# A change to a kernel

A Trainium2 kernel in Tile. Each change is traced through the code before it is run; then its result is given, and at the end why.

## The inputs

From the reference program:

~~~python
D_MODEL = 1024
BATCH = 1
SEQ = 256
DEPTH = 1
N_MEM = 256
EPS = 1e-6
S5_WIDTH = D_MODEL // 2
S5_GROUP = 16
S5_GROUPS = S5_WIDTH // S5_GROUP
S5_STATE = 64
DT_MIN = 1e-3
DT_MAX = 1e-1
M_WIDTH = D_MODEL // 2
M_HEADS = 4
M_HEAD_DIM = M_WIDTH // M_HEADS
M_CONV = 4
M_CHUNK = 128
X_HEADS = 4
X_HEAD_DIM = D_MODEL // X_HEADS
D_FF = ((8 * D_MODEL // 3 + 255) // 256) * 256
FFN_CONV = 3
IN_WIDTHS = (S5_WIDTH, M_WIDTH, M_WIDTH, M_WIDTH, M_WIDTH, M_HEADS, M_HEADS, 2 * D_MODEL)
IN_WIDTH = sum(IN_WIDTHS)
DEPTH_2 = 2
Q_BLOCK = 128
LN_EPS = 1e-5
RMS_EPS = 1e-5
N_BUCKETS = 32
MAX_DISTANCE = 2048
N_BIAS_COLS = 16
A_HEADS = 4
A_QK = 64
A_V = 128
B_PAIRS = ((128, 1), (512, 4), (2048, 16))
B_HEADS = 4
B_DIM = 64
C_HEADS = 8
C_KV_GROUPS = 2
C_DIM = 64
CMP_LEN = 32
CMP_STRIDE = 16
CMP_HIDDEN = 256
SLC_BLOCK = 64
SLC_TOP_N = 16
SLC_Q_CHUNK = 32
WIN_SIZE = 512
D_HEADS = 8
D_Q_LORA = 384
D_KV_LORA = 256
D_NOPE = 64
D_ROPE = 32
D_V = 64
ROPE_THETA = 10000.0
CONV_W = 3
def setup_inputs(seed=0):
    out = dict(first_inputs(seed))
    for name, value in second_inputs(seed + 1).items():
        if name != "x":
            out[name + "_2"] = value
    return out
def setup_inputs(seed=0):
    import zlib
    import numpy as np
    out = dict(_drawn_inputs(seed))
    spreads = {}
    factors = {'s5_lam_re': 64.0,
     's5_lam_im': 41.72,
     's5_b_re': 60.504,
     's5_b_im': 59.528,
     's5_c_re': 58.384,
     's5_c_im': 59.496,
     's5_log_dt': 43.184,
     's5_b_glu': 8.0,
     'm_conv_b': 8.0,
     'm_b_i': 8.0,
     'm_norm_g': 4.997,
     'b_gate': 8.0,
     'x_norm_g': 8.0,
     'mem_norm_g': 8.0,
     'f_norm_g': 3.629,
     'f_conv_b': 7.372,
     'ev_lambda_2': 3.395,
     'ev_subln_2': 8.0,
     'od_cmp_pe_2': 8.0,
     'od_q_norm_2': 8.0,
     'od_kv_norm_2': 8.0,
     'ffn_conv_b_2': 8.0}
    for name, (base, spread) in spreads.items():
        noise = np.random.default_rng([zlib.crc32(name.encode()), seed]).standard_normal(out[name].shape)
        drawn = base * np.exp(spread * noise) if base else spread * noise
        out[name] = jnp.asarray(drawn.astype(out[name].dtype))
    for name, factor in factors.items():
        out[name] = (out[name] * factor).astype(out[name].dtype)
    return out
~~~

## The kernel

This version passes the check below. Parts that the changes do not touch are left out, as marked.

~~~python
import itertools
import math
from contextlib import ExitStack
import numpy as np
import concourse.bacc as bacc
import concourse.bass as bass
import concourse.tile as tile
from concourse import mybir
from concourse.bass_utils import run_bass_kernel_spmd
F32 = mybir.dt.float32
F32R = mybir.dt.float32r
AF = mybir.ActivationFunctionType
ALU = mybir.AluOpType
AX = mybir.AxisListType
PSUM = bass.MemoryType.PSUM
DRAM = bass.MemoryType.DRAM
P = 128
S = 256
D = 1024
NEG = -1.0e30
E32 = float(np.float32(math.e))
ECOR = math.e / E32 - 1.0
DFF = 2816
NFF = DFF // P
ALPHA = 4.0 ** 0.25
LAM_INIT = 0.8 - 0.6 * math.exp(-0.3 * 0)
MAGIC = 12582912.0
WPRI = 300
NRAW = 7
NRMS = 12
ORDER = ("kv0 ks w0 q w1 c0 tm c1 ckv kr CS0 CS1 CO0 kn CS2 CO1 CS3 CO2 kd CO3 cq uk uv uq DS0 DS1 DO0 DS2 DO1 DS3 "
         "DO2 DO3").split()
EORDER = ("aq av keep AS0 AS1 AO0 AO1 bq0 bq1 bq2 BS0 bv1 BS1 an bv0 bv2 BO0 BO1").split()
RA = 4
RG = 3
NROD = 7
WXB = 2
LPRI = 600
def bucket(dist):
    n = np.maximum(dist, 0)
    nf = np.maximum(n, 1).astype(np.float32)
    large = 16 + (np.log(nf / np.float32(16)) / np.float32(math.log(2048 / 16)) * np.float32(16)).astype(np.int32)
    return np.where(n < 16, n, np.minimum(large, 31))
def column_orders():
# ... lines 45 to 72 left out
    o["ev_fm"], o["ev_tm"] = fm, tm
    up = []
    for n in range(NFF):
        up += r(n * 128, 128) + r(DFF + n * 128, 128)
    o["ff_up"] = up
    return o
def chunked(w, C, cols=None, rows=None):
    w = np.asarray(w)
    if rows is not None:
        w = w[rows]
    if cols is not None:
        w = w[:, cols]
    K, N = w.shape
    kt = K // P
    return np.ascontiguousarray(
        w.reshape(kt, P, N // C, C).transpose(2, 1, 0, 3).reshape(N // C, P, kt * C))
def fcol(v):
    v = np.asarray(v).reshape(-1)
    return np.ascontiguousarray(v.reshape(-1, P).T)
def fcols(m):
    m = np.asarray(m)
    t, n = m.shape
    return np.ascontiguousarray(m.reshape(t, n // P, P).transpose(2, 1, 0).reshape(P, -1))
class Pack:
    def __init__(self):
        self.parts, self.off, self.n = [], {}, 0
    def add(self, name, arr):
        arr = np.asarray(arr)
        full = np.zeros((P, arr.shape[1]), np.float32)
        full[: arr.shape[0]] = arr
        self.off[name] = (self.n, arr.shape[1])
        self.n += arr.shape[1]
        self.parts.append(full)
    def array(self):
        return np.ascontiguousarray(np.concatenate(self.parts, axis=1))
def host_arrays(i):
    g = {k: np.asarray(v) for k, v in i.items()}
    o = column_orders()
    A = {}
# ... lines 112 to 155 left out
    pk.add("m_bif", np.tile(np.concatenate([g["m_b_i"][0], g["m_b_f"][0]])[None], (P, 1)))
# ... lines 157 to 167 left out
    pk.add("lam", np.tile(g["ev_lambda_2"].reshape(1, 256), (P, 1)))
# ... lines 169 to 176 left out
    ps = Pack()
# ... lines 178 to 192 left out
    one = np.ones((64, S), np.float32)
# ... lines 194 to 219 left out
    for h in range(4):
        for p in range(3):
            sel[1 + p, 8 + h * 3 + p] = 1.0
            tcols.append(4 + 4 * p + h)
    A["btab"] = np.ascontiguousarray(np.concatenate(
        [np.concatenate([g["rel_bias_2"][:, tcols], sel], axis=0), oh], axis=1))
    return A, (pk.off, ps.off, po.off, pe_.off)
def program(tc, nc, a, offs, dump=lambda n, t: None):
    with ExitStack() as ctx:
        _program(ctx, tc, nc, a, offs, dump)
def _program(ctx, tc, nc, a, offs, dump):
    V, ACT, G, PE = nc.vector, nc.scalar, nc.gpsimd, nc.tensor
    off_c, off_s, off_o, off_e = offs
    pool = lambda st, name, bufs, **k: st.enter_context(tc.tile_pool(name=name, bufs=bufs, **k))
# ... lines 234 to 246 left out
    def T(pl, shape, tag, dt=F32, **k):
        cnt[0] += 1
        return pl.tile(list(shape), dt, tag=tag, name="%s_%d" % (tag, cnt[0]), **k)
    mult, add, sub = ALU.mult, ALU.add, ALU.subtract
    stt = V.scalar_tensor_tensor
    tt = V.tensor_tensor
# ... lines 253 to 257 left out
    C = {k: consts[:, o:o + n] for k, (o, n) in off_c.items()}
# ... lines 259 to 264 left out
    G.memset(zero, 0.0)
    ebase = T(cp, [P, 16], "ebase")
    G.memset(ebase, E32)
    def bc(ap, shape):
        return ap.to_broadcast(list(shape))
    def pexp(x, shape, tag):
        n = shape[-1]
        assert len(shape) == 2
        r = T(sm, shape, tag)
        G.tensor_tensor(r, ebase[:shape[0], :n], x, op=ALU.pow)
        c = T(sm, shape, tag + "c")
        ts(c, x, ECOR, 1.0, op0=mult, op1=add)
        tt(r, r, c, op=mult)
        return r
    def wload(name, i, c0=0, c1=None):
        src = a[name][i]
        src = src[:, c0:src.shape[-1] if c1 is None else c1]
        n = src.shape[-1]
        with tc.high_priority(WPRI):
            raw = T(wr, [P, n], "raw")
            nc.sync.dma_start(raw, src)
            hi, lo = [T(next(wp[s]), [P, n], s, F32R) for s in ("hi", "lo")]
            ACT.copy(hi, raw)
            tt(lo, raw, hi, op=sub)
        return hi, lo
    def fm_mm(ps, w, kt, cw, c0, xh, xl, start=True, stop=True, skip=False):
        hi, lo = w
        for k in range(kt):
            o = k * cw + c0
            mm(ps, hi[:, o:o + P], xh[:, k, :], start=start and k == 0, stop=False, skip_group_check=skip)
            mm(ps, hi[:, o:o + P], xl[:, k, :], start=False, stop=False, skip_group_check=skip)
            mm(ps, lo[:, o:o + P], xh[:, k, :], start=False, stop=stop and k == kt - 1, skip_group_check=skip)
    def tm_mm(ps, w, ks, cw, tok, xh, xl, start=True, stop=True, skip=False):
        hi, lo = w
        t = slice(tok * P, tok * P + P)
        for j, k in enumerate(ks):
            wsl = slice(j * cw, (j + 1) * cw)
            mm(ps, xh[:, k, t], hi[:, wsl], start=start and j == 0, stop=False, skip_group_check=skip)
            mm(ps, xh[:, k, t], lo[:, wsl], start=False, stop=False, skip_group_check=skip)
            mm(ps, xl[:, k, t], hi[:, wsl], start=False, stop=stop and j == len(ks) - 1, skip_group_check=skip)
    class Two:
        def __init__(self, *tiles):
            self.tiles = tiles
        def __getitem__(self, ix):
            return self.tiles[ix[1]][ix[0], ix[2]]
    def gemm_pairs(name, pairs, kt, xh, xl, evac, cw=P, single=None, raw=None, join=False, ahead=None, ring=None,
                   joint=None):
        for j, pr in enumerate(pairs):
            early_ = 0 if raw is None else min(2, raw["tiles"])
            apart = early_ == 1 or (single is not None and j == len(pairs) - 1)
            if early_ == 2:
                rps = raw["banks"](2)
                for n in range(2):
                    fm_mm(rps[n], wload(name, 2 * pr + n), kt, P, 0, raw["h"], raw["l"])
                evac(j, raw["fix"](rps))
                continue
            pl_, tag_ = next(ring) if ring and not apart else (pg, "g")
            ps = T(pl_, [P, 2, S], tag_) if not apart else None
            for n in range(2):
                nt = 2 * pr + n
                per = cw // P
                if n < early_:
                    rps = raw["banks"](1)
                    fm_mm(rps[0], wload(name, nt), kt, P, 0, raw["h"], raw["l"])
                    continue
                if nt % per == 0:
                    segs = [(k, min(8, kt - k)) for k in range(0, kt, 8)]
                    if ahead:
                        segs, ws = ahead.pop(0)
                    else:
                        ws = [wload(name, nt // per, k * cw, (k + m) * cw) for k, m in segs]
                if early_:
                    pn = T(pa, [P, S], "a")
                else:
                    pn = T(pg, [P, S], "g") if apart else ps[:, n, :]
                for (k, m), w in zip(segs, ws):
                    fm_mm(pn, w, m, cw, (nt % per) * P, xh[:, k:], xl[:, k:],
                          start=k == 0 and (apart or not join or n == 0), stop=k + m == kt, skip=join)
                if apart and not early_:
                    single(nt, pn)
            if early_:
                evac(j, Two(raw["fix"](rps)[:, 0, :], pn))
            elif not apart:
                evac(j, ps)
    def fm_joint(ps, w, ks, X, first, last):
        hi, lo = w
        f2 = ps.rearrange("p a s -> p (a s)")
        for j, k in enumerate(ks):
            o = slice(j * P, j * P + P)
            mm(f2, hi[:, o], X[:, k].rearrange("p a s -> p (a s)"), start=first and j == 0, stop=False,
               skip_group_check=True)
            mm(ps[:, 0, :], lo[:, o], X[:, k, 0, :], start=False, stop=last and j == len(ks) - 1,
               skip_group_check=True)
    def gemm_joint(name, kt, X, joint, single, ring):
        xh, xl = X[:, :, 0, :], X[:, :, 1, :]
        for nt in range(8):
            segs = [range(k, min(k + 8, kt)) for k in range(0, kt, 8)]
            if nt == 7:
                pn = T(pg, [P, S], "g")
            else:
                pl_, tag_ = next(ring)
                pn = T(pl_, [P, 2, S], tag_)
            for ks in segs:
                w = wload(name, nt, ks[0] * P, (ks[-1] + 1) * P)
                if nt == 7:
                    fm_mm(pn, w, len(ks), P, 0, xh[:, ks[0]:], xl[:, ks[0]:], start=ks[0] == 0, stop=ks[-1] + 1 == kt)
                else:
                    fm_joint(pn, w, ks, X, ks[0] == 0, ks[-1] + 1 == kt)
            (single if nt == 7 else joint)(nt, pn)
    def gemm32(name, pairs, kt, x32, evac, cw=256):
        for j, pr in enumerate(pairs):
            ps = T(pg, [P, 2, S], "g")
            with tc.high_priority(WPRI):
                raw = T(wr, [P, kt * cw], "raw")
                nc.sync.dma_start(raw, a[name][pr])
            for n in range(2):
                for k in range(kt):
                    o = k * cw + n * P
                    mm(ps[:, n, :], raw[:, o:o + P], x32[:, k, :], start=k == 0, stop=k == kt - 1)
            evac(j, ps)
    def gemm_tm(name, ch, xh, xl, evac, cw=256):
        for j, c in enumerate(ch):
            if cw == 256:
# ... lines 388 to 392 left out
            for k0 in range(0, 8, step):
                k1 = min(8, k0 + step)
                w = wload(name, c, cw * k0, cw * k1)
                for t in range(2):
                    tm_mm(pt[t], w, range(k0, k1), cw, t, xh, xl,
                          start=k0 == 0 and (t == 0 or cw > 256), stop=k1 == 8, skip=cw == 256)
            evac(j, ps if cw == 256 else pt)
    def col_sums(st, groups):
        total = sum(len(lst) for lst in groups)
        seen = 0
        todo = [list(g) for g in groups]
        while any(todo):
            for c, lst in enumerate(todo):
                if not lst:
                    continue
                p = lst.pop(0)
                seen += 1
                for b in range(2):
                    mm(st[:, 2 * c + b:2 * c + b + 1], p[:, b * P:(b + 1) * P], ones[:, 0:1],
                       start=seen == 1 and b == 0, stop=seen == total and b == 1, skip_group_check=True)
    def pair_sums(pieces, st, col):
        for b in range(2):
            lst = [(p, n) for p, w in pieces for n in range(w)]
            for k, (p, n) in enumerate(lst):
                mm(st[:, col + b:col + b + 1], p[:, n, b * P:(b + 1) * P], ones[:, 0:1],
                   start=k == 0, stop=k == len(lst) - 1)
    def tiles(x, kt):
        n = kt - 2 if kt > 4 else 0
        out = [x[:, k:k + 2, :] for k in range(0, n, 2)]
        return out, [x[:, k, :] for k in range(n, kt)]
    def folded(pairs, singles):
        if not pairs:
            return list(singles)
        acc = T(tp, [P, 2, S], "sqa", bufs=2)
        G.tensor_tensor(acc, pairs[0], pairs[1], op=add)
        for p in pairs[2:]:
            tt(acc, acc, p, op=add)
        one = acc[:, 0, :]
        tt(one, one, acc[:, 1, :], op=add)
        for p in singles[:-1]:
            tt(one, one, p, op=add)
        return [one, singles[-1]]
    def squares(x, kt):
        pairs, singles = tiles(x, kt)
        o1, o2 = [], []
        for p in pairs:
            sq = T(tp, [P, 2, S], "sq", bufs=3)
            act(sq, p, AF.Square)
            o1.append(sq)
        for p in singles:
            sq = T(tp, [P, S], "sq1", bufs=2)
            act(sq, p, AF.Square)
            o2.append(sq)
        return o1, o2
    def row_bcast(cols, at=None):
        rb = T(*(at or (pm,)), [P, len(cols) * P], "g" if at else "m")
        for j, c in enumerate(cols):
            mm(rb[:, j * P:(j + 1) * P], bc(c, [P, P]), ident, start=True, stop=True)
        return rb
    def rstd_cols(st, n, d, eps, tag):
        ms = T(sm, [P, n], tag + "ms")
        act(ms, st, AF.Copy, scale=1.0 / d, bias=eps)
        r = T(sm, [P, n], tag + "r")
        G.tensor_tensor(r, ms, mhalf[:, :n], op=ALU.pow)
        return r
    def rms_cols(x, kt, eps, at=None):
        st = T(*(at or (pm,)), [P, 2], "g" if at else "m")
        col_sums(st, [folded(*squares(x, kt))])
        return rstd_cols(st, 2, kt * P, eps, "rms")
    def split(src, h, l, scale=None):
        if scale is None:
            ACT.copy(h, src)
            tt(l, src, h, op=sub)
        else:
            act(h, src, AF.Copy, scale=scale)
            stt(l, src, scale, h, op0=mult, op1=sub)
    def half(v, tag):
        h = T(cp, list(v.shape), tag)
        ts(h, v, 0.5, None, op0=mult)
        return h
    def raw_scaled(x, g, b, n):
        uh, ul = T(hp, [P, 8, n], "xh", F32R), T(hp, [P, 8, n], "xl", F32R)
        with tc.high_priority(LPRI):
            for c, v in zip(range(S, n), (g, b)):
                split(v, uh[:, :, c], ul[:, :, c])
            for k in range(8):
                act(uh[:, k, 0:S], x[:, k, :], AF.Copy, scale=g[:, k:k + 1])
                stt(ul[:, k, 0:S], x[:, k, :], g[:, k:k + 1], uh[:, k, 0:S], op0=mult, op1=sub)
        return dict(h=uh, l=ul, n=n)
    def rms_split(x, kt, g, eps, h, l, pl):
        with tc.high_priority(LPRI):
            r = rms_cols(x, kt, eps)
        raw = raw_scaled(x, g, None, S)
        with tc.high_priority(LPRI):
            rb = row_bcast([r[:, 0:1], r[:, 1:2]])
            rs = T(tp, [P, S], "rs")
            ACT.copy(rs, rb)
            for k in range(kt):
                t = T(tp, [P, S], "sq", bufs=3)
                stt(t, x[:, k, :], g[:, k:k + 1], rs, op0=mult, op1=mult)
                split(t, h[:, k, :], l[:, k, :])
        places = iter([(pa, "a")] * 4 + [(pg, "g")] * 3)
        def banks(n):
            raw["tiles"] -= n
            pl_, tag = next(places)
            ps = T(pl_, [P, 2, S], tag)
            return [ps[:, j, :] for j in range(n)]
        def fix(rps):
            f = T(pl, [P, 2, S], "fx", bufs=2)
            for n in range(2):
                tt(f[:, n, :], rps[n], rs, op=mult)
            return f
        raw.update(fix=fix, banks=banks, tiles=NRMS)
        return raw
    def rms_defer(x, kt, g, eps, h, l, at=None):
        for k in range(kt):
            act(h[:, k, :], x[:, k, :], AF.Copy, scale=g[:, k:k + 1])
            stt(l[:, k, :], x[:, k, :], g[:, k:k + 1], h[:, k, :], op0=mult, op1=sub)
        r = rms_cols(x, kt, eps, at)
        rb = row_bcast([r[:, 0:1], r[:, 1:2]], at)
        rs = T(tp, [P, S], "rs")
        ACT.copy(rs, rb)
        return rs, r
    def back(v):
        return v.rearrange("p (t s) -> p t s", t=2)[:, :, ::-1]
    def halves(v):
        return v.rearrange("p (t s) -> p t s", t=2)
    def back2(v):
        return v.rearrange("p a (t s) -> p a t s", t=2)[:, :, :, ::-1]
    def halves2(v):
        return v.rearrange("p a (t s) -> p a t s", t=2)
    def bc2(rs):
        return bc(rs[:, None, :], [P, 2, S])
    def act_split():
        return T(hp, [P, 8, S], "xh", F32R), T(hp, [P, 8, S], "xl", F32R)
    def ffn(norm, up, dn, cw, cb, both, evac):
        with tc.tile_pool(name="ff%d" % cnt[0], bufs=1) as fp:
            h, l = T(fp, [P, 8, S], "nh", F32R), T(fp, [P, 8, S], "nl", F32R)
            raw = norm(h, l, fp)
            mx = T(fp, [P, NFF, 2, S], "mx", F32R)
            mh, ml = mx[:, :, 0, :], mx[:, :, 1, :]
            def conv(ps, col):
                y = T(fp, [P, S], "cv", bufs=4)
                act(y, ps, AF.Identity, bias=cb[:, col:col + 1], scale=cw[:, 3 * col + 2:3 * col + 3])
                stt(y[:, 1:], ps[:, :S - 1], cw[:, 3 * col + 1:3 * col + 2], y[:, 1:], op0=mult, op1=add)
                stt(y[:, 2:], ps[:, :S - 2], cw[:, 3 * col:3 * col + 1], y[:, 2:], op0=mult, op1=add)
                return y
            def ev(n, ps):
                if both:
                    ya = conv(ps[:, 0, :], n)
                    yb = conv(ps[:, 1, :], NFF + n)
                    ge = T(fp, [P, S], "ge", bufs=2)
                    act(ge, ya, AF.Gelu_apprx_tanh)
                    tt(ge, ge, yb, op=mult)
                else:
                    yb = conv(ps[:, 1, :], n)
                    ge = T(fp, [P, S], "ge", bufs=2)
                    act(ge, yb, AF.Gelu_apprx_tanh)
                    tt(ge, ge, ps[:, 0, :], op=mult)
                split(ge, mh[:, n, :], ml[:, n, :])
            ring = itertools.cycle([(pa, "a")] * RA + [(pg, "g")] * RG) if RA else None
            gemm_pairs(up, range(NFF), 8, h, l, ev, raw=raw, ring=ring)
            gemm_joint(dn, NFF, mx, evac["joint"], evac["single"], ring)
    def residual(x, xn):
        def ev(j, ps):
            tt(xn[:, 2 * j:2 * j + 2, :], ps, x[:, 2 * j:2 * j + 2, :], op=add)
        def single(n, ps):
            with tc.high_priority(LPRI):
                tt(xn[:, n, :], ps, x[:, n, :], op=add)
        def joint(n, ps):
            tt(xn[:, n, :], ps[:, 0, :], x[:, n, :], op=add)
            tt(xn[:, n, :], ps[:, 1, :], xn[:, n, :], op=add)
        return dict(evac=ev, single=single, joint=joint)
    def s5_prep(bp):
        t16 = lambda tag, n=16: T(bp, [P, n], tag)
        lr, li, ldt = C["lr"], C["li"], C["ldt"]
        dt = pexp(ldt, [P, 16], "s5dt")
        xr, th = t16("xr"), t16("th")
        tt(xr, lr, dt, op=mult)
        tt(th, li, dt, op=mult)
        er = pexp(xr, [P, 16], "s5er")
        def rnd(out, x, scale):
            ts(out, x, scale, MAGIC, op0=mult, op1=add)
            ts(out, out, MAGIC, None, op0=sub)
        n, r = t16("n"), t16("r")
        rnd(n, th, 2.0 / math.pi)
        stt(r, n, -1.5703125, th, op0=mult, op1=add)
        stt(r, n, -4.837512969970703125e-4, r, op0=mult, op1=add)
        stt(r, n, -7.549789948768648e-8, r, op0=mult, op1=add)
        z, sn, cn, w = t16("z"), t16("sn"), t16("cn"), t16("w")
        tt(z, r, r, op=mult)
        ts(sn, z, -1.9515295891e-4, 8.3321608736e-3, op0=mult, op1=add)
        tt(sn, sn, z, op=mult)
        stt(sn, sn, -1.6666654611e-1, z, op0=add, op1=mult)
        stt(sn, sn, 1.0, r, op0=mult, op1=mult)
        tt(sn, sn, r, op=add)
        ts(cn, z, 2.443315711809948e-5, -1.388731625493765e-3, op0=mult, op1=add)
        tt(cn, cn, z, op=mult)
        stt(cn, cn, 4.166664568298827e-2, z, op0=add, op1=mult)
        tt(cn, cn, z, op=mult)
        stt(cn, z, -0.5, cn, op0=mult, op1=add)
        ts(cn, cn, 1.0, None, op0=add)
        j, cq, sq = t16("j"), t16("cq"), t16("sq")
        rnd(j, n, 0.25)
        stt(j, j, -4.0, n, op0=mult, op1=add)
        stt(w, j, -1.0, j, op0=mult, op1=ALU.max)
        ts(cq, w, -1.0, 1.0, op0=mult, op1=add)
        ts(sq, w, -1.0, 2.0, op0=mult, op1=add)
        tt(sq, sq, j, op=mult)
        pr = T(bp, [P, 16, 5], "pr")
        pi = T(bp, [P, 16, 5], "pi")
        G.memset(pr[:, :, 0:1], 1.0)
        G.memset(pi[:, :, 0:1], 0.0)
        ar, ai = pr[:, :, 1], pi[:, :, 1]
        def cmul(orr, oi, xr_, xi_, yr, yi):
            n_ = len(orr.shape) > 2 and orr.shape[2] or 1
            sh = list(orr.shape)
            t = [T(bp, sh, "cm%d_%d" % (n_, q_), bufs=2) for q_ in range(4)]
            tt(t[0], xr_, yr, op=mult)
            tt(t[1], xi_, yi, op=mult)
            tt(t[2], xr_, yi, op=mult)
            tt(t[3], xi_, yr, op=mult)
            tt(orr, t[0], t[1], op=sub)
            tt(oi, t[2], t[3], op=add)
        cs_, sn_ = t16("cs_"), t16("sn_")
        cmul(cs_, sn_, cn, sn, cq, sq)
        tt(ar, er, cs_, op=mult)
        tt(ai, er, sn_, op=mult)
        den, a1 = t16("den"), t16("a1")
        tt(den, lr, lr, op=mult)
        tt(z, li, li, op=mult)
        tt(den, den, z, op=add)
        V.reciprocal(den, den)
        nli = t16("nli")
        ts(nli, li, -1.0, None, op0=mult)
        cmul(pr[:, :, 2], pi[:, :, 2], ar, ai, ar, ai)
        sq2 = lambda X: bc(X[:, :, 2:3], [P, 16, 2])
        ts(a1, ar, -1.0, None, op0=add)
# ... lines 631 to 635 left out
        cmul(cr[:, :, 2], ci[:, :, 2], cr[:, :, 3], ci[:, :, 3], ar, ai)
        cmul(cr[:, :, 0:2], ci[:, :, 0:2], cr[:, :, 2:4], ci[:, :, 2:4], sq2(pr), sq2(pi))
        cmul(pr[:, :, 3:5], pi[:, :, 3:5], pr[:, :, 1:3], pi[:, :, 1:3], sq2(pr), sq2(pi))
        NL = 5
        akr, aki, akn = T(bp, [P, NL, 16], "akr"), T(bp, [P, NL, 16], "aki"), T(bp, [P, NL, 16], "akn")
        V.tensor_copy(akr[:, 0, :], pr[:, :, 4])
        V.tensor_copy(aki[:, 0, :], pi[:, :, 4])
        for k in range(1, NL):
            cmul(akr[:, k, :], aki[:, k, :], akr[:, k - 1, :], aki[:, k - 1, :], akr[:, k - 1, :], aki[:, k - 1, :])
        ts(akn, aki, -1.0, None, op0=mult)
        return cr, ci, pr, pi, akr, aki, akn
    def s5(bp, b2, K5, U, prep):
        cr, ci, pr, pi, akr, aki, akn = prep
        NL = 5
        CR = T(bp, [P, 16, 5, 2, 16], "CR")
        CN = T(bp, [P, 16, 5, 2, 16], "CN")
        KS = T(bp, [P, 16, P], "KS")
        VR = T(bp, [P, 16, P], "gs")
        VI = T(bp, [P, 16, P], "gm")
# ... lines 655 to 661 left out
        b_re, b_im, c_re, c_im = g16("b_re"), g16("b_im"), g16("c_re"), g16("c_im")
        def outer(eng, xa, ya, xb, yb, nt, tag):
            sh = [P, 4, nt, 16]
            m = []
            for x_, y_ in ((xa, ya), (xb, yb)):
                t = T(bp, sh, tag + str(len(m)))
                eng.tensor_tensor(t, bc(x_[:, :, :, None], sh), bc(y_[:, :, None, :], sh), op=mult)
                m.append(t)
            return m
        halves = [(g, slice(64 * g, 64 * g + 64)) for g in range(2)]
        for b in range(4):
            s4 = slice(4 * b, 4 * b + 4)
            BR, BI = bt[b % 2][:, 0], bt[b % 2][:, 1]
            crb, cib, brb, bib = cr[:, s4, :], ci[:, s4, :], b_re[:, s4, :], b_im[:, s4, :]
            prb, pib, xrb, xib = pr[:, s4, :], pi[:, s4, :], c_re[:, s4, :], c_im[:, s4, :]
            m = outer(V, crb, brb, cib, bib, 4, "mb")
            for g, hs in halves:
# ... lines 679 to 688 left out
            for src, dst in ((BR, VR), (BI, VI)):
                tr = T(pa, [P, 4, P], "a")
                for q in range(4):
                    PE.transpose(tr[:, q, :], src[:, q].rearrange("p t g h -> p (t g h)"), ident)
                ACT.copy(dst[:, s4, :], tr)
            kp = T(pa, [32, 4, P], "a")
            for q in range(4):
# ... lines 696 to 700 left out
            for t in range(4):
                ACT.copy(KS[32 * t:32 * t + 32, s4, 32 * t:], kp[:, :, :P - 32 * t])
        us = T(dr, [16, 32, 4, 64], "us")
        U2 = T(bp, [P, 16, 64], "U2")
# ... lines 705 to 707 left out
        ST = T(bp, [P, 2, 16, 65], "ST")
        V.memset(ST[:, :, :, 0:1], 0.0)
        for b in range(4):
            vp = T(pa, [P, 2, 4, 64], "a")
            for r_, W in enumerate((VR, VI)):
                for q in range(4):
                    mm(vp[:, r_, q, :], W[:, 4 * b + q, :], U2[:, 4 * b + q, :], start=True, stop=True)
            ACT.copy(ST[:, :, 4 * b:4 * b + 4, 1:], vp)
        def combine(k, d0, n_):
            d = 1 << k
# ... lines 718 to 736 left out
        for b in range(2):
            yp = T(pa, [P, 2, 4, 64], "a")
            for k in range(2 * b, 2 * b + 2):
# ... lines 740 to 748 left out
                Y = Y4[:, k]
# ... lines 750 to 753 left out
    def s5_glu(bp, b2, y):
        yx = T(bp, [P, 2, 4, S], "KS", F32R)
        ysh, ysl = yx[:, 0], yx[:, 1]
        bgl = half(C["b_glu"], "bglu")
        def ev(j_, ps):
            s2 = slice(2 * j_, 2 * j_ + 2)
            sg = T(b2, [P, 2, S], "msg", bufs=1)
            for q in range(2):
                act(sg[:, q], ps[:, q, :], AF.Tanh, bias=bgl[:, 2 * j_ + q:2 * j_ + q + 1], scale=0.5)
            stt(sg, sg, 1.0, y[:, s2, :], op0=add, op1=mult)
            split(sg, ysh[:, s2, :], ysl[:, s2, :], 0.5)
        gemm32("w_glu", range(2), 4, y, ev)
        return ysh, ysl
    def mlstm(bp, b2, K5, ifs, qk, vm, og):
# ... lines 768 to 776 left out
        tt(s_, s_, z, op=mult)
        tt(q_, s_, s_, op=mult)
# ... lines 779 to 792 left out
        tt(w, ig, bcum, op=sub)
# ... lines 794 to 800 left out
        M = T(bp, [4, 2, P], "M")
# ... lines 802 to 855 left out
    def transpose_out(src_blocks, pl=None, tag="a"):
        tr = T(pl or pa, [P, 4, P], tag)
        for k, b in enumerate(src_blocks):
            PE.transpose(tr[:, k, :], b, ident)
        return tr
    def cross(ap_, x1):
# ... lines 862 to 864 left out
        ms_, mc_ = rms_defer(mem, 8, C["mem_norm_g"], 1e-6, memh, meml)
        kh, kl = [T(ap_, [P, 8, S], "k" + s, F32R) for s in "hl"]
        vh, vl = [T(ap_, [P, 2, D], "v" + s, F32R) for s in "hl"]
        def scaled(ps, rs, h, l):
            t = T(tp, [P, 2, S], "sq", bufs=3)
            tt(t, ps, bc2(rs), op=mult)
            split(t, h, l)
        def ev_k(j, ps):
            s2 = slice(2 * j, 2 * j + 2)
            scaled(ps, ms_, kh[:, s2, :], kl[:, s2, :])
        def ev_v(j, ps):
            for t in range(2):
                c = slice(j * 256, (j + 1) * 256)
                split(ps[:, t, :], vh[:, t, c], vl[:, t, c], mc_[:, t:t + 1])
        gemm_pairs("x_wk", range(4), 8, memh, meml, ev_k)
        gemm_tm("x_wv", range(4), memh, meml, ev_v)
        xh, xl = act_split()
        rs, _ = rms_defer(x1, 8, C["x_norm_g"], 1e-6, xh, xl)
        qh, ql = [T(ap_, [P, 8, S], "q" + s, F32R) for s in "hl"]
        oh, ol = T(ap_, [P, 8, S], "oh", F32R), T(ap_, [P, 8, S], "ol", F32R)
        def x_scores(h, ps):
# ... lines 886 to 905 left out
        def x_out(h, p):
            tr = transpose_out([p[:, t, m * P:(m + 1) * P] for m in range(2) for t in range(2)])
            pT = T(ap_, [P, 2, 2, S], "xpT", F32R, bufs=2)
            split(tr.rearrange("p (m t) b -> p m (t b)", m=2), pT[:, 0], pT[:, 1])
            o = T(pm, [P, 2, S], "m")
            for d in range(2):
                for m in range(2):
                    c = slice(h * 256 + d * P, h * 256 + (d + 1) * P)
                    mm(o[:, d, :], vh[:, m, c], pT[:, 0, m, :], start=m == 0, stop=False)
                    mm(o[:, d, :], vh[:, m, c], pT[:, 1, m, :], start=False, stop=False)
                    mm(o[:, d, :], vl[:, m, c], pT[:, 0, m, :], start=False, stop=m == 1)
            split(o, oh[:, 2 * h:2 * h + 2, :], ol[:, 2 * h:2 * h + 2, :])
        held = []
        def ev(h, ps):
            held.append((h, x_scores(h, ps)))
            if h >= 1:
                x_out(*held.pop(0))
        gemm_pairs("x_wq", range(4), 8, xh, xl, ev)
        x_out(*held.pop(0))
        x2 = T(xp, [P, 8, S], "x")
        gemm_pairs("x_wo", range(4), 8, oh, ol, **residual(x1, x2))
        return x2
    def ln_stats(z):
        with tc.high_priority(LPRI):
            st = T(pm, [P, 4], "m")
            col_sums(st, [folded(*tiles(z, 8)), folded(*squares(z, 8))])
        return st
    def ln_rstd(st):
        nmu, mq = T(sm, [P, 2], "lnmu"), T(sm, [P, 2], "lnmq")
        act(nmu, st[:, 0:2], AF.Copy, scale=-1.0 / D)
        act(mq, st[:, 2:4], AF.Copy, scale=1.0 / D, bias=1e-5)
        var = T(sm, [P, 2], "lnv")
        G.tensor_tensor(var, nmu, nmu, op=mult)
        G.tensor_tensor(var, mq, var, op=sub)
        r = T(sm, [P, 2], "lnr")
        G.tensor_tensor(r, var, mhalf[:, :2], op=ALU.pow)
        return nmu, r
    def layer_norm(z, g, b, h, l, xn, pl, tr_="lnrow", tf="fx"):
        st = ln_stats(z)
        raw = raw_scaled(z, g, b, S + 2)
        with tc.high_priority(LPRI):
# ... lines 947 to 950 left out
            rs = T(pl, [P, 2, S], tr_)
            ACT.copy(rs.rearrange("p a s -> p (a s)"), rb)
            rr, rn = rs[:, 0], rs[:, 1]
            for k, w in ((0, 1), (1, 1), (2, 2), (4, 2), (6, 2)):
# ... lines 955 to 963 left out
        places = iter([(pa, "a")] * 4 + [(pg, "g")] * 3)
        def banks(n):
            raw["tiles"] -= n
            return [T(pl_, [P, raw["n"]], tag) for pl_, tag in (next(places) for _ in range(n))]
        def fix(rps):
            f = T(pl, [P, 2, S], tf, bufs=2)
            for n in range(len(rps)):
                wgb = T(sm, [P, 2], "wgb")
                V.tensor_copy(wgb, rps[n][:, S:S + 2])
                act(f[:, n, :], rn, AF.Identity, scale=wgb[:, 0:1], bias=wgb[:, 1:2])
                t = T(tp, [P, S], "sq", bufs=3)
                tt(t, rps[n][:, 0:S], rr, op=mult)
                tt(f[:, n, :], f[:, n, :], t, op=add)
            return f
        raw.update(fix=fix, banks=banks, tiles=NRAW if tf == "fx" else NROD)
        return raw
    def last_norm(z):
# ... lines 981 to 986 left out
        def turn(k):
            for t in range(2):
                PE.transpose(zt[t][k // 4][:, (k % 4) * P:(k % 4 + 1) * P], z[:, k, t * P:(t + 1) * P], ident)
# ... lines 990 to 1003 left out
    def residual_a(x, zt):
        def ev(j, ps):
            s2 = slice(2 * j, 2 * j + 2)
            stt(zt[:, s2, :], x[:, s2, :], ALPHA, ps, op0=mult, op1=add)
        def single(n, ps):
            with tc.high_priority(LPRI):
                stt(zt[:, n, :], x[:, n, :], ALPHA, ps, op0=mult, op1=add)
        def joint(n, ps):
            stt(zt[:, n, :], x[:, n, :], ALPHA, ps[:, 0, :], op0=mult, op1=add)
            tt(zt[:, n, :], ps[:, 1, :], zt[:, n, :], op=add)
        return dict(evac=ev, single=single, joint=joint)
    def biased(out, ps, bias, scale, low, init=3e38):
        V.tensor_tensor_reduce(out, ps, bias, -scale, init, add, ALU.min, low)
    def pv(o, v0, v1, pT):
        mm(o, v0, pT[:, 0:S], start=True, stop=False)
        mm(o[:, P:S], v1, pT[:, S:S + P], start=False, stop=True)
    def pv_pair(o, heads, first, last):
        for r, (v0, v1, pT) in enumerate(heads):
            mm(o[64 * r:64 * r + 64, :], v0, pT[:, 0:S], start=first, stop=False, skip_group_check=True)
        for r, (v0, v1, pT) in enumerate(heads):
            mm(o[64 * r:64 * r + 64, P:S], v1, pT[:, S:S + P], start=False, stop=last, skip_group_check=True)
    def attention(steps, kind, count, score, out):
        held = {}
        for n in range(count):
            def first(n=n):
                held[n] = score(n)
            def second(n=n):
                out(n, held.pop(n))
            steps["%sS%d" % (kind, n)] = first
            steps["%sO%d" % (kind, n)] = second
    def even(ap_, xh, xl, W, rs, rc, keep):
        q = T(ap_, [P, 4, S], "eq")
        k = T(ap_, [P, 4, S], "ek")
        va = T(ap_, [P, 2, 512], "eva")
        yh, yl = T(ap_, [P, 6, S], "eyh", F32R), T(ap_, [P, 6, S], "eyl", F32R)
        oa_ = []
# ... lines 1040 to 1047 left out
        def evq(j, ps):
            s2 = slice(2 * (j % 2), 2 * (j % 2) + 2)
            if j < 2:
                tt(back2(q[:, s2, :]), halves2(ps), halves2(bc2(rs)), op=mult)
            else:
                tt(k[:, s2, :], ps, bc2(rs), op=mult)
        def evva(j, ps):
            for t in range(2):
                act(va[:, t, j * 256:(j + 1) * 256], ps[:, t, :], AF.Copy, scale=rc[:, t:t + 1])
        def a_scores(h2):
            wts = T(ap_, [P, 2, 3 * P], "ew", bufs=2)
# ... lines 1059 to 1082 left out
        def a_out(h2, wts):
            o = T(pm, [P, 2, S], "m")
            for hh in range(2):
                tr = transpose_out([wts[:, hh, j * P:(j + 1) * P] for j in range(3)])
                pT = T(ap_, [P, 3 * P], "epT", bufs=3)
                ACT.copy(pT, tr[:, 0:3].rearrange("p a b -> p (a b)"))
                hv = slice((2 * h2 + hh) * P, (2 * h2 + hh) * P + P)
                pv(o[:, hh, :], va[:, 0, hv], va[:, 1, hv], pT)
            if not oa_:
                oa_.append(T(ap_, [P, 4, S], "ek"))
            V.tensor_copy(halves2(oa_[0][:, 2 * h2:2 * h2 + 2, :]), back2(o))
        def a_norm():
# ... lines 1095 to 1112 left out
        def evb(i, dst, order):
            def f(j, ps):
                tt(order(dst[:, 2 * i:2 * i + 2, :]), halves2(ps), halves2(bc2(rs)), op=mult)
            return f
        def evvb(i):
            def f(j, ps):
                for t in range(2):
                    act(vb[:, i, t, :], ps[:, t, :], AF.Copy, scale=rc[:, t:t + 1])
            return f
        def b_qk(i):
            gemm_pairs("ev_fm", [4 + 2 * i], 8, xh, xl, evb(i, qb, back2))
            gemm_pairs("ev_fm", [5 + 2 * i], 8, xh, xl, evb(i, kb, halves2))
        def b_scores(h2):
            pb = []
            for t in range(2):
# ... lines 1128 to 1150 left out
                for hh in range(2):
                    ts(sb[:, hh], sb[:, hh], den[:, hh:hh + 1], None, op0=mult)
                pb.append(sb)
            return pb
        def b_out(h2, pb):
            o = T(pm, [P, S], "m")
            for i in range(3):
                pT = []
                for hh in range(2):
                    tr = transpose_out([pb[0][:, hh, i, :], pb[1][:, hh, i, 0:P], pb[1][:, hh, i, P:S]])
                    pT.append(T(ap_, [P, 3 * P], "epT", bufs=3))
                    ACT.copy(pT[hh], tr[:, 0:3].rearrange("p a b -> p (a b)"))
                hv = [slice((2 * h2 + hh) * 64, (2 * h2 + hh) * 64 + 64) for hh in range(2)]
                pv_pair(o, [(vb[:, i, 0, hv[hh]], vb[:, i, 1, hv[hh]], pT[hh]) for hh in range(2)], i == 0, i == 2)
            split(back(o), halves(yh[:, 4 + h2, :]), halves(yl[:, 4 + h2, :]))
        steps = dict(aq=lambda: gemm_pairs("ev_fm", range(4), 8, xh, xl, evq),
                     av=lambda: gemm_tm("ev_tm", range(2), xh, xl, evva), keep=keep, an=a_norm)
        for i in range(3):
# ... lines 1169 to 1175 left out
    def odd(ap_, xh, xl, W, KO, raw):
        X2 = T(ap_, [P, 2, 2, S], "s4")
        X = [X2[:, j] for j in range(2)]
        KH = [T(ap_, [P, 2, S], "okh%d" % g, F32R) for g in range(2)]
        KL = [T(ap_, [P, 2, S], tag, F32R) for tag in ("oks", "ocx")]
        grp = (slice(0, 64), slice(64, 128))
        for g in range(2):
            ACT.copy(KL[g][grp[1 - g]], bc(zero[grp[1 - g], None, :], [64, 2, S]))
        out = []
        def heads():
            if not out:
                out.extend(T(ap_, [P, 8, S], tag, F32R) for tag in ("oyh", "oyl"))
            return out
        def evc(j, ps):
            if j == 1:
                for g in range(2):
                    for r in range(2):
                        ACT.copy(KH[g][grp[r]], ps[grp[g]])
                    tt(KL[g][grp[g]], ps[grp[g]], KH[g][grp[g]], op=sub)
                return
            for u in range(2):
                V.tensor_copy(X[u][0:64, 0, :], ps[0:64, u, :])
                ACT.copy(X[u][64:128, 0, 0:S - 1], ps[0:64, u, 1:S])
                V.tensor_copy(X[u][0:64, 1, :], ps[64:128, u, :])
                ACT.copy(X[u][64:128, 1, 0:S - 1], ps[64:128, u, 1:S])
# ... lines 1201 to 1203 left out
        def kv0():
            gemm_pairs("od_fm", [0], 8, xh, xl, evc, raw=raw)
            for u in range(2):
              xe = T(ap_, [P, 16, 2, 16], "ow1", bufs=2)
              xes.append(xe)
              G.memset(xe, 0.0)
              for half in range(2):
                  src = X[u][:, :, 16 * half:16 * half + 240].rearrange("p g (c l) -> p l g c", l=16)[:, 0:16:2]
                  tt(xe[:, 8 * half:8 * half + 8, :, 0:15], src,
                     bc(pe[:, u, 8 * half:8 * half + 8][:, :, None, None], [P, 8, 2, 15]), op=add)
# ... lines 1214 to 1216 left out
        def evv(j, pt):
            gn = T(ap_, [P, 2, 24], "ogn")
            for t in range(2):
                ACT.copy(vs[:, t, :], pt[t][:, 0:256])
                act(gn[:, t, :], pt[t][:, 256:280], AF.Exp, scale=-1.0)
            ts(gn, gn, 1.0, None, op0=add)
            V.reciprocal(gn, gn)
            gp = T(pm, [P, 48], "m")
            mm(gp, KO["flip"], gn.rearrange("p t c -> p (t c)"), start=True, stop=True)
            V.tensor_copy(gt.rearrange("p t c -> p (t c)"), gp)
        def evqr(j, ps):
            for n in range(2):
                ACT.copy(back(late["q"][:, 2 * j + n, :]), halves(ps[:, n, :]))
            s2 = slice(2 * j, 2 * j + 2)
            for g in range(2):
                src, QS = late["q"][grp[g], s2, :], late["QS"][g]
                ACT.copy(QS[grp[g], s2, :], src)
                tt(QS[grp[1 - g], s2, :], src, QS[grp[g], s2, :], op=sub)
        def qproj():
            late["q"] = T(ap_, [P, 4, S], "s4")
            QS = T(hp, [P, 2, 4, S], "xh", F32R)
            late["QS"] = [QS[:, g] for g in range(2)]
            gemm_pairs("od_fm", [3, 4], 8, xh, xl, evqr, raw=raw)
        def ksproj():
            gemm_pairs("od_fm", [1], 8, xh, xl, lambda j, ps: evc(1, ps), raw=raw)
        kcb = T(ap_, [P, 2, 16], "okc")
        G.memset(kcb, 0.0)
        VB = T(ap_, [P, 8, 64], "ovb")
        w1s = [[], []]
        def cmp_w(u):
            n = 4 * 256
            with tc.high_priority(WPRI):
                if u == 0:
                    t2 = T(ap_, [P, 2 * n], "oyh")
                    w1s[u] += [T(ap_, [P, n], "csb1", bufs=2) for _ in range(2)] + [t2[:, :n], t2[:, n:]]
                else:
                    t2 = T(ap_, [P, 2 * n], "oyl")
                    w1s[u] += [t2[:, :n], t2[:, n:], T(wr, [P, n], "raw"), T(wr, [P, n], "raw")]
                for qr in range(4):
                    nc.sync.dma_start(w1s[u][qr], a["cmp_w1"][4 * u + qr])
# ... lines 1257 to 1294 left out
        def tmproj():
            gemm_tm("od_tm", [0], xh, xl, evv, cw=280)
# ... lines 1297 to 1331 left out
        def c_scores(i):
            QS = late["QS"]
# ... lines 1334 to 1377 left out
        def evk(j, ps):
            ACT.copy(late["ckv"], ps)
        def ckvproj():
            late["ckv"] = T(ap_, [P, 2, S], "ockv")
            gemm_pairs("od_fm", [2], 8, xh, xl, evk)
        def ckvnorm():
            ckx, ckv = T(hp, [P, 2, 2, S], "xl", F32R), late["ckv"]
            late["ckx"] = ckx
            late["k"] = rms_defer(ckv, 2, C["kv_norm"], 1e-5, ckx[:, 0], ckx[:, 1], (pg,))
        def cqproj():
            cqb = T(ap_, [P, 2, 3, S], "ocx", F32R)
            late["cqx"] = cqx = [cqb[:, n] for n in range(2)]
            for n in range(3):
                ps = T(pg, [P, S], "g")
                fm_mm(ps, wload("od_fm", 10 + n), 8, P, 0, xh, xl)
                ACT.copy(cq[:, n, :], ps)
            qrs, _ = rms_defer(cq, 3, C["q_norm"], 1e-5, cqx[0], cqx[1], (pg,))
            te = late["te"] = T(ap_, [P, 2, S], "oks")
            tt(te, KO["teo"].rearrange("p (a s) -> p a s", a=2), bc2(qrs), op=mult)
        def krproj():
            ps = T(pg, [P, S], "g")
            fm_mm(ps, wload("od_fm", 13), 8, P, 0, xh, xl)
            t = T(tp, [P, S], "sq", bufs=3)
            kr = late["kr"] = T(ap_, [P, S], "okr")
            tt(kr[0:64], ps[64:128], KO["ts"][64:128], op=mult)
            tt(t[0:64], ps[0:64], KO["tc"][0:64], op=mult)
            tt(kr[0:64], kr[0:64], t[0:64], op=add)
        def kdcopy():
            kr, KD = late["kr"], T(hp, [P, 8, S], "xh")
            late["KD"] = KD
            for par in range(2):
                rr = slice(64, 128) if par == 0 else slice(0, 64)
                V.tensor_copy(KD[rr, par:8:2, :], bc(kr[0:64, None, :], [64, 4, S]))
        def evuk(j, ps):
            KD, krs = late["KD"], late["k"][0]
            for n in range(2):
                c = 2 * j + n
                tt(KD[0:64, 2 * c, :], ps[0:64, n, :], krs[0:64], op=mult)
                tt(KD[64:128, 2 * c + 1, :], ps[64:128, n, :], krs[64:128], op=mult)
        def ukproj():
            ckx = late["ckx"]
            gemm_pairs("od_uk", range(2), 2, ckx[:, 0], ckx[:, 1], evuk, cw=512)
        def uvproj():
            ckx, krc = late["ckx"], late["k"][1]
            vd = late["vd"] = T(ap_, [P, 2, 512], "s4")
            wv = wload("od_uv", 0)
            for t in range(2):
                ps = T(pg, [P, 512], "g")
                tm_mm(ps, wv, range(2), 512, t, ckx[:, 0], ckx[:, 1])
                act(vd[:, t, :], ps, AF.Copy, scale=krc[:, t:t + 1])
        def evuq(j, ps):
            tt(late["QD"][:, 2 * j:2 * j + 2, :], ps, late["te"], op=mult)
        def uqproj():
            late["QD"] = T(hp, [P, 8, S], "xl")
            gemm_pairs("od_uq", range(4), 3, *late["cqx"], evuq, cw=256)
        blk = ((0, slice(0, P)), (1, slice(P, 3 * P)))
        def d_scores(h2):
            KD, QD = late["KD"], late["QD"]
# ... lines 1436 to 1452 left out
        def d_out(h2, sb):
            vd = late["vd"]
            o = T(pm, [P, S], "m")
            pT = []
            for hh in range(2):
                tr = transpose_out([sb[:, hh, j * P:(j + 1) * P] for j in range(3)])
                pT.append(T(ap_, [P, 3 * P], "epT", bufs=3))
                ACT.copy(pT[hh], tr[:, 0:3].rearrange("p a b -> p (a b)"))
            hv = [slice((2 * h2 + hh) * 64, (2 * h2 + hh) * 64 + 64) for hh in range(2)]
            pv_pair(o, [(vd[:, 0, hv[hh]], vd[:, 1, hv[hh]], pT[hh]) for hh in range(2)], True, True)
            yh, yl = heads()
            split(o, yh[:, 4 + h2, :], yl[:, 4 + h2, :])
# ... lines 1465 to 1471 left out
    with ExitStack() as ph:
# ... lines 1473 to 1494 left out
        U = T(bp, [P, 4, 4, 64], "U")
        def ev_u(j, ps):
            for n in range(2):
                tt(U[:, 2 * j + n], ps[:, n, :].rearrange("p (c t) -> p t c", t=4),
                   rs.rearrange("p (c t) -> p t c", t=4), op=mult)
# ... lines 1500 to 1521 left out
        def ev_vif(j, pt):
            for t in range(2):
                act(vm[:, t, 0:2, 0:128], pt[t][:, 0:256].rearrange("p (h d) -> p h d", h=2), AF.Copy,
                    scale=rc[:, t:t + 1])
                stt(ifs[:, t, :], pt[t][:, 256:264], rc[:, t:t + 1], C["m_bif"], op0=mult, op1=add)
        def ev_vm(j, ps):
            for t in range(2):
                act(vm[:, t, 2:4, 0:128], ps[:, t, :].rearrange("p (h d) -> p h d", h=2), AF.Copy,
                    scale=rc[:, t:t + 1])
        rch = half(rc, "rch")
        bgt = half(C["b_gate"], "bgt")
        def ev_o(j, ps):
            for t in range(2):
                o = og[:, t, j * 256:(j + 1) * 256]
                act(o, ps[:, t, :], AF.Tanh, scale=rch[:, t:t + 1])
                ts(o, o, 0.5, 0.5, op0=mult, op1=add)
# ... lines 1538 to 1543 left out
        def ev_g(j, ps):
            dst = gs if j < 4 else gm
            gp = T(b2, [P, 2, S], "mcv")
            tt(gp, ps, bc2(rs), op=mult)
            for n in range(2):
                act(dst[:, (2 * j + n) % 8, :], gp[:, n, :], AF.Tanh, bias=bgt[:, 2 * j + n:2 * j + n + 1],
                    scale=0.5)
        gemm_pairs("w_fm", range(6, 14), 8, xh, xl, ev_g)
        ysh, ysl = s5_glu(bp, b2, y5)
        def ev_bs(j, ps):
            s2 = slice(2 * j, 2 * j + 2)
            stt(gs[:, s2, :], gs[:, s2, :], 1.0, ps, op0=add, op1=mult)
        gemm_pairs("w_brs", range(4), 4, ysh, ysl, ev_bs, cw=256)
        mgh, mgl = act_split()
        def ev_bm(j, ps):
            s2 = slice(2 * j, 2 * j + 2)
            stt(gm[:, s2, :], gm[:, s2, :], 1.0, ps, op0=add, op1=mult)
            tt(gm[:, s2, :], gm[:, s2, :], gs[:, s2, :], op=add)
            split(gm[:, s2, :], mgh[:, s2, :], mgl[:, s2, :], 0.5)
# ... lines 1563 to 1578 left out
    def keep():
        for k in range(8):
            stt(xa[:, k, :], x3[:, k, :], C["final_norm_g"][:, k:k + 1], rs, op0=mult, op1=mult)
    vec = T(dr, [20, 384], "vec")
    def hankel(h0, n):
        return bass.AP(vec.tensor, vec.offset + 384 * h0, [[1, P], [384, n], [1, S]])
    with ExitStack() as ph:
# ... lines 1586 to 1593 left out
        W = T(ap_, [P, 16, S], "W")
# ... lines 1595 to 1599 left out
    for i in range(2):
        def norm(j, zt, xn):
            g, b = C["ln_g%d%d" % (i, j)], C["ln_b%d%d" % (i, j)]
            return lambda h, l, pl, *tags: layer_norm(zt, g, b, h, l, xn, pl, *tags)
        if i == 1:
            with ExitStack() as ph:
# ... lines 1606 to 1608 left out
                KO = {k: cod[:, o:o + n] for k, (o, n) in off_o.items()}
                W = T(ap_, [P, 8, S], "W")
# ... lines 1611 to 1626 left out
def kernel(**inputs):
    arrays, offs = host_arrays(inputs)
    nc = bacc.Bacc("TRN2", target_bir_lowering=False, num_devices=1)
    a = {k: nc.dram_tensor(k, v.shape, F32, kind="ExternalInput").ap() for k, v in arrays.items()}
    a["out"] = nc.dram_tensor("out", (S, D), F32, kind="ExternalOutput").ap()
    with tile.TileContext(nc, schedule_with_timeline_sim=True) as tc:
        program(tc, nc, a, offs)
    r = run_bass_kernel_spmd(nc, [arrays], core_ids=[0])
    o = np.asarray(r.results[0]["out"])
    return o.reshape(1, S, D)
~~~

## The check

Each version is built for the chip and then run in the instruction-level simulator with its race detector on. The run must end, and the outputs must be finite and agree with the reference within bounds. A version can fail by a data race, a semaphore race, a deadlock, NaN or inf, wrong values, a read of memory that it has not written, or a refusal by the build. The simulator fills memory that was never written with NaN and refuses most reads of bytes that still belong to an earlier tile. Tile gives a tile its slot at its first write; tiles of one tag take their slots in the order in which the code first writes them, while other ready work may be reordered; a deadlock over slots is found when the kernel is built.

## Change 1, to the kernel above

~~~diff
--- before.py
+++ after.py
@@ -307,8 +307,12 @@
             self.tiles = tiles
         def __getitem__(self, ix):
             return self.tiles[ix[1]][ix[0], ix[2]]
+    class Sum(Two):
+        def total(self, n, out):
+            tt(out, self.tiles[n][:, 0, :], self.tiles[n][:, 1, :], op=add)
+            return out
     def gemm_pairs(name, pairs, kt, xh, xl, evac, cw=P, single=None, raw=None, join=False, ahead=None, ring=None,
-                   joint=None):
+                   joint=None, wide=None):
         for j, pr in enumerate(pairs):
             early_ = 0 if raw is None else min(2, raw["tiles"])
             apart = early_ == 1 or (single is not None and j == len(pairs) - 1)
@@ -317,6 +321,14 @@
                 for n in range(2):
                     fm_mm(rps[n], wload(name, 2 * pr + n), kt, P, 0, raw["h"], raw["l"])
                 evac(j, raw["fix"](rps))
+                continue
+            if wide is not None and not early_:
+                banks = []
+                for n in range(2):
+                    pl_, tag_ = next(ring)
+                    banks.append(T(pl_, [P, 2, S], tag_))
+                    fm_joint(banks[n], wload(name, 2 * pr + n), range(kt), wide, True, True)
+                evac(j, Sum(*banks))
                 continue
             pl_, tag_ = next(ring) if ring and not apart else (pg, "g")
             ps = T(pl_, [P, 2, S], tag_) if not apart else None
@@ -527,7 +539,8 @@
         return T(hp, [P, 8, S], "xh", F32R), T(hp, [P, 8, S], "xl", F32R)
     def ffn(norm, up, dn, cw, cb, both, evac):
         with tc.tile_pool(name="ff%d" % cnt[0], bufs=1) as fp:
-            h, l = T(fp, [P, 8, S], "nh", F32R), T(fp, [P, 8, S], "nl", F32R)
+            hl = T(fp, [P, 8, 2, S], "nhl", F32R)
+            h, l = hl[:, :, 0, :], hl[:, :, 1, :]
             raw = norm(h, l, fp)
             mx = T(fp, [P, NFF, 2, S], "mx", F32R)
             mh, ml = mx[:, :, 0, :], mx[:, :, 1, :]
@@ -545,13 +558,15 @@
                     act(ge, ya, AF.Gelu_apprx_tanh)
                     tt(ge, ge, yb, op=mult)
                 else:
-                    yb = conv(ps[:, 1, :], n)
+                    wide = isinstance(ps, Sum)
+                    yb = conv(ps.total(1, T(fp, [P, S], "sg", bufs=2)) if wide else ps[:, 1, :], n)
+                    va = ps.total(0, T(fp, [P, S], "sv", bufs=2)) if wide else ps[:, 0, :]
                     ge = T(fp, [P, S], "ge", bufs=2)
                     act(ge, yb, AF.Gelu_apprx_tanh)
-                    tt(ge, ge, ps[:, 0, :], op=mult)
+                    tt(ge, ge, va, op=mult)
                 split(ge, mh[:, n, :], ml[:, n, :])
             ring = itertools.cycle([(pa, "a")] * RA + [(pg, "g")] * RG) if RA else None
-            gemm_pairs(up, range(NFF), 8, h, l, ev, raw=raw, ring=ring)
+            gemm_pairs(up, range(NFF), 8, h, l, ev, raw=raw, ring=ring, wide=None if both else hl)
             gemm_joint(dn, NFF, mx, evac["joint"], evac["single"], ring)
     def residual(x, xn):
         def ev(j, ps):
~~~

### Trace

1. The diff, in order.
 - New `class Sum(Two)`. `total(n, out)` issues one `tt` over the two halves of `tiles[n]` and writes `out`.
 - `gemm_pairs` gains `wide=None`.
 - New branch in `gemm_pairs`: two ring tiles per pair, tags "a"/"g", shape [P, 2, S], one `fm_joint` each, then `evac(j, Sum(*banks))`.
 - `ffn`: tiles "nh" and "nl" become one tile "nhl" [P, 8, 2, S] F32R, with views `h` and `l`.
 - `ev`, else arm: two new tiles "sg" and "sv", two bufs each, filled by `total`; the final multiply reads `va`.
 - The call passes `wide=None if both else hl`.

2. The "nhl" tile. The old tiles held 8 * 256 * 4 = 8192 bytes each per partition; the new one holds 16384, the same total. `h[:, k, :]` is 256 contiguous elements starting at element 512k, and `l[:, k, :]` starts at 512k + 256. Could a norm write miss part of it? `rms_split` writes both views for k = 0..7 through `split`. In `layer_norm` the writes to `h` and `l` are left out; they receive the same shapes as before, now with a row step of 512. `mx` already uses this layout through `mh` and `ml`. The names and index ranges close this for the printed writers.

3. Which pairs take the new branch? With `both` false the norm is `layer_norm(..., tf="fx")`, so `tiles=NRAW` = 7.
 - Pairs 0, 1 and 2: `early_` is 2, and the count goes 7, 5, 3, 1. They `continue` before the new branch and hand `ev` the SBUF tile from `fix`.
 - Pair 3: `early_` is 1, so `wide is not None and not early_` is false. The old path runs and hands `ev` a `Two`, not a `Sum`; `isinstance(ps, Sum)` is false and the old reads are taken.
 - Pairs 4 to 21: `early_` is 0, so 18 pairs take the new branch.
With `both` true, `wide` is None and nothing changes there. The dispatch holds.

4. The matmuls of pair 4. `wload(name, 8)` loads the whole row of 8 * 128 = 1024 columns, which equals the old single segment (0, 8). In `fm_joint`, k = 0: `X[:, 0].rearrange("p a s -> p (a s)")` is 512 contiguous elements, the h row then the l row. The `hi` matmul writes 512 fp32, exactly one 2 KiB bank, with `start` true. The `lo` matmul then accumulates into `ps[:, 0, :]` with start false. At k = 7 the `lo` matmul carries `stop`. The bank holds hi*xh + lo*xh in half 0 and hi*xl in half 1. Does a half lose its bits? Only one `start` falls in the bank, and it covers both halves. The Trainium skill's PSUM page gives that first matmul a clear over the whole bank followed by an overwrite, so every later write accumulates. The three products match `fm_mm`. The arithmetic before evacuation closes.

5. The ring. It cycles a, a, a, a, g, g, g. Pair 4 takes a, a; pair 5 takes a, a; pair 6 takes g, g; pair 7 takes g, a; 18 pairs take 36 entries, so `gemm_joint` begins at entry 36 mod 7 = 1. Could two tiles of one pair wait on each other for a slot? Each pair needs at most two banks, and both are released by reads in that pair's own `ev`, which follows in code order. No tile is held across pairs. No slot cycle appears in the printed lines.

6. The evacuation of pair 4. `ps.total(1, T(fp, [P, S], "sg", bufs=2))` runs `tt(out, self.tiles[n][:, 0, :], self.tiles[n][:, 1, :], op=add)`. `tt` is `V.tensor_tensor`, so this is a VectorE instruction. `tiles[1]` is a tile of `pl_`, which is `pa` or `pg`; these receive matmul outputs, so they lie in PSUM. Both tensor inputs, half 0 and half 1 of one bank, are therefore in PSUM. Is that legal? The Trainium skill's page on PSUM states that a VectorE instruction may take at most one tensor input from PSUM, and that given two the chip reads the second as zeros without an error. Neither exempt case covers this one: no operand is a pointer scalar, and no match instruction is involved.

7. Does some printed line move one half to SBUF first? `Sum` only stores the banks, and `total` reads them directly; no copy stands between. The comparable evacuation in `residual_a` is split in two: `stt(... ps[:, 0, :] ...)` reads `x` from SBUF, then `tt(zt[:, n, :], ps[:, 1, :], zt[:, n, :], op=add)` takes one PSUM input. The new line collapses the two. All 36 `total` calls of one `ffn` call (18 pairs, two each) have the same pair of operands, in every schedule. The suspicion stays open as a fault.

8. The remaining reads. `conv` receives "sg" in SBUF: one `act` and two `stt` over `ps[:, :S - 1]` and `ps[:, :S - 2]`, all written by `total` beforehand. "sv" is written before `tt(ge, ge, va, op=mult)`. Two bufs each suffice, since each tile dies inside its pair. The added space is 2 * 2 * 1024 = 4096 bytes per partition; the SBUF total cannot be formed from the printed lines. No missing writer is found.

9. How the fault would show. If the operands are checked, an illegal instruction stops the build before any run. If nothing checked it, the chip's rule would drop hi*xl, a low-order correction of the split product, so finite and slightly wrong values would follow. A simulator that added both halves would give correct ones. The rule is a static property of the two operands' memory, which a build can see.

10. Weighing. Ring, accumulation flags, dispatch and layout all close. The one fault is certain: VectorE adding two PSUM halves in `Sum.total`. The forecast is a refusal by the build over that operand pair, with wrong values second.

Verdict before the run: the build refuses it (chance of passing: 16 in 100).

### Result

The version was refused by the build.

~~~text
AssertionError: tensor_tensor: in0 and in1 cannot both be in PSUM; an instruction reads at most one non-scalar input from PSUM (copy one to SBUF first)
  line 569, in ffn: gemm_pairs(up, range(NFF), 8, h, l, ev, raw=raw, ring=ring, wide=None if both else hl)
  line 331, in gemm_pairs: evac(j, Sum(*banks))
  line 562, in ev: yb = conv(ps.total(1, T(fp, [P, S], "sg", bufs=2)) if wide else ps[:, 1, :], n)
  line 312, in total: tt(out, self.tiles[n][:, 0, :], self.tiles[n][:, 1, :], op=add)
~~~

## Trying a fix

Step 6 found this fault: the refused `tensor_tensor` is the `tt` in `total`, whose `in0` and `in1` are halves 0 and 1 of one PSUM bank. One half must pass through SBUF first; `out` can hold it, so one repair in `total` serves both callers.

~~~diff
--- before.py
+++ after.py
@@ -310,5 +310,6 @@
     class Sum(Two):
         def total(self, n, out):
-            tt(out, self.tiles[n][:, 0, :], self.tiles[n][:, 1, :], op=add)
+            ACT.copy(out, self.tiles[n][:, 1, :])
+            tt(out, out, self.tiles[n][:, 0, :], op=add)
             return out
     def gemm_pairs(name, pairs, kt, xh, xl, evac, cw=P, single=None, raw=None, join=False, ahead=None, ring=None,
~~~

The copy reads one PSUM half and the add reads SBUF `out` plus the other half, so the refused pair is gone for all 36 calls of one `ffn` call. Values stay the three-product sum. The patch adds no tile. What the refusal may have hidden is space: "sg" and "sv" hold 4096 bytes per partition beyond the old kernel, and the total rests on left-out pools. Slot order looks sound, so passing is likely. Chance of passing: 80 in 100.

The patched version passed the check.

The pass confirms that with half 1 copied into `out` and half 0 added there, the version builds and computes right values in the simulator; it was not run on a chip. The patch cures the fault for the check, and the wide branch, the ring and "nhl" all stay. It gives up the single-instruction sum: each `total` now also issues a ScalarE copy. The space doubt in the forecast, a guess at left-out pools, did not come true.

## Why change 1 failed

The Trainium skill's PSUM page allows a VectorE instruction at most one tensor input from PSUM, and the builder holds `tensor_tensor` to it. Before the change, the wide pairs took the old path: `fm_mm` accumulated all three products into one half per output tile, so each VectorE instruction of `ev` took at most one tensor input from PSUM. The printed `joint` of `residual_a` keeps to the same limit: its `tt` takes `ps[:, 1, :]` and `zt[:, n, :]`.

On a chip. The build refuses this version, so no program exists and nothing reaches a chip.

The trace in hindsight. Step 6 decided it, by placing both operands of `tt` in PSUM and naming the limit; step 7 checked that no copy stood between. Step 3 pairs `both` false with `layer_norm`, which no printed call of `ffn` shows; given that, the counts for one `ffn` call hold on recounting: 7, 5, 3, 1 for the early tiles, 18 wide pairs, 36 ring entries, and 36 `total` calls. Step 9 left open whether the builder tests the operands; the assertion settles that it does. The patched version passed, which supports the closings in steps 2 to 5 and 8 on layout, accumulation, ring and writers as far as the check tests them. Step 2 rested in part on the left-out writes of `layer_norm`, and step 8 formed no SBUF total; the patched version built with the same tiles.

To carry over. When a VectorE instruction takes two tensor inputs, check the memory of both: at most one may be in PSUM, whatever the operation. Pointer scalars do not count, nor do the inputs of the two match-instruction pairs that the page exempts.
